# A change to a kernel

A Trainium2 kernel in raw Bass. Each change is traced through the code before it is run; then its result is given, and at the end why.

## The inputs

From the reference program:

~~~python
D_MODEL = 1024
BATCH = 1
SEQ = 256
DEPTH = 2
CHUNK = 64
Q_BLOCK = 128
N_A_LAYERS = DEPTH // 2
N_B_LAYERS = DEPTH - N_A_LAYERS
CONV_WIDTH = 31
D_FF = 4 * D_MODEL
N_HEADS = 8
QK_NOPE_DIM = 128
QK_ROPE_DIM = 64
QK_HEAD_DIM = QK_NOPE_DIM + QK_ROPE_DIM
V_HEAD_DIM = 128
Q_LORA_RANK = 384
KV_LORA_RANK = 256
ROPE_BASE = 10000.0
RMS_EPS = 1e-6
LN_EPS = 1e-5
HEAD_DIM = 64
ROPE_DIM = HEAD_DIM // 4
ROPE_THETA = 500000.0
N_FOX_HEADS = 8
N_DSA_HEADS = 8
N_MOBA_HEADS = D_MODEL // HEAD_DIM
DSA_KV_RANK = 128
DSA_NOPE_DIM = HEAD_DIM - ROPE_DIM
DSA_V_DIM = HEAD_DIM
N_IDX_HEADS = 4
IDX_DIM = 64
DSA_TOPK_MAX = 256
MOBA_BLOCK = 256
MOBA_TOPB_MAX = 3
D_FF_2 = 2816
CONV_WIDTH_2 = 3
MOBA_Q_CHUNK = 16
EPS = 1e-6
N_EVEN = (DEPTH + 1) // 2
N_ODD = DEPTH // 2
FOX_WIDTH = N_FOX_HEADS * HEAD_DIM
DSA_WIDTH = N_DSA_HEADS * HEAD_DIM
EVEN_IN_DIM = sum(EVEN_SIZES)
ODD_IN_DIM = 3 * N_MOBA_HEADS * HEAD_DIM
_drawn_inputs = setup_inputs
def setup_inputs(seed=0):
    out = dict(first_inputs(seed))
    for name, value in second_inputs(seed + 1).items():
        if name != "x":
            out[name + "_2"] = value
    return out
def setup_inputs(seed=0):
    import zlib
    import numpy as np
    out = dict(_drawn_inputs(seed))
    spreads = {}
    factors = {'conv_b_pw1': 2.865,
     'conv_ln_b': 2.749,
     'mla_q_norm_g': 3.315,
     'attn_norm_2': 8.0,
     'ffn_norm_2': 8.0,
     'final_norm_2': 2.91,
     'b_fox_f_2': 5.232,
     'g_ckv_2': 8.0,
     'w_uk_2': 2.951,
     'conv_b_2': 8.0}
    for name, (base, spread) in spreads.items():
        noise = np.random.default_rng([zlib.crc32(name.encode()), seed]).standard_normal(out[name].shape)
        drawn = base * np.exp(spread * noise) if base else spread * noise
        out[name] = __import__('jax').numpy.asarray(drawn.astype(out[name].dtype))
    for name, factor in factors.items():
        out[name] = (out[name] * factor).astype(out[name].dtype)
    return out
~~~

## The kernel

This version passes the check below. Parts that the changes do not touch are left out, as marked.

~~~python
from contextlib import ExitStack
import numpy as np
import concourse.bass as bass
from concourse import mybir
P = 128
D = 1024
T = 256
DC = D // P
TT = T // P
D_FF = 4096
FC = D_FF // P
D_FF2 = 2816
# ... lines 13 to 18 stand in the diff
MOBA_HEADS = 16
HD = 64
ROPE2 = 16
IDX_HEADS = 4
# ... lines 23 to 26 left out
SW = 256.0
SX = 4.0
SF = 1.0
INV = 1.0 / (SW * SX)
# ... lines 31 to 35 left out
RING = 4
# ... lines 37 to 39 left out
SPAN = P + T
F32 = mybir.dt.float32
F16 = mybir.dt.float16
# ... lines 43 to 45 left out
STREAM = [("pw1", 4), ("pw2", 2), ("ff1_0", 8), ("ff2_0", 8), ("kv", 1), ("dq", 1), ("ukv", 1), ("uq", 2),
          ("wo", 2), ("ff1_1", 8), ("ff2_1", 8), ("even", 6), ("oute", 2), ("up_0", 11), ("down_0", 8),
          ("odd", 6), ("outo", 2), ("up_1", 11), ("down_1", 8)]
FIRST = {}
UNITS = 0
for _name, _n in STREAM:
    FIRST[_name] = UNITS
# ... lines 53 to 57 left out
QUARTER = HALF // 4
SPREAD = {"mla": (1, 2 * FIRST["uq"] + 5, 2), "even": (0, 2 * FIRST["even"] + 12, 4), "moba": (0, 2 * FIRST["odd"] + 13, 3)}
def spread(kind, step, last):
    first, g, halves = SPREAD[kind]
# ... lines 62 to 69 stand in the diff
VCOL = {}
VCOLS = 0
# ... lines 72 to 78 stand in the diff
for _name, _n in CONSTANTS:
    CCOL[_name] = CCOLS
    CCOLS += _n
NORMS = [("mix_pre_0", DC), ("mix_post_0", DC), ("ffn_pre_0", DC), ("ffn_post_0", DC), ("mix_pre_1", DC),
# ... lines 83 to 86 left out
NORM_CHUNKS = dict(NORMS)
for _i, (_name, _n) in enumerate(NORMS):
    NORM_AT[_name] = _i
def _starts(names):
    at, found = 0, {}
# ... lines 92 to 97 left out
POSTS = ("mix_post_0", "ffn_post_0", "mix_post_1", "ffn_post_1")
SCALE_AT = _starts(["mix_pre_0", "kv_norm", "q_norm", "g_ckv"])
# ... lines 100 to 111 stand in the diff
    c = np.zeros((P, CCOLS), np.float32)
    def put(name, value):
        value = np.asarray(value, np.float32)
# ... lines 115 to 120 stand in the diff
        return np.concatenate([m[:P, :P], m[P:, :]], axis=1)
    put("mla_mask", spans(k // CHUNK <= q // CHUNK))
    put("causal", spans(k <= q))
    d = np.arange(P)
# ... lines 125 to 148 left out
def conformer_mla_fox_dsa_moba_kernel(nc, w_stream, vec_dram, const_dram, x_dram, pos_dram, out_dram):
    with ExitStack() as ctx:
        def sb(name, shape, dt=F32):
            return ctx.enter_context(nc.sbuf_tensor(name, shape, dt))
        def sem(name):
            return ctx.enter_context(nc.semaphore(name))
# ... lines 155 to 157 left out
        vec = sb("vec", [P, VCOLS])
        cst = sb("cst", [P, CCOLS])
        h = sb("h", [P, DC, T])
        m = sb("m", [P, DC, T])
        sq = sb("sq", [P, DC, T])
        xn = sb("xn", [P, DC, T])
        x_hi = sb("x_hi", [P, DC, T], F16)
        x_lo = sb("x_lo", [P, DC, T], F16)
        f_hi = sb("f_hi", [P, FC, T], F16)
        f_lo = sb("f_lo", [P, FC, T], F16)
        qT = sb("qT", [P, 12, T])
        kT = sb("kT", [P, 9, T])
        val = f_lo[:, FC // 2:, :].rearrange("p c t -> p (c t)").bitcast(F32).rearrange("p (t d) -> p t d", t=TT)
        stat = sb("stat", [P, 5, T])
        tmp = sb("tmp", [P, 4, T])
# ... lines 173 to 180 left out
        idx = sb("idx", [P, 2, SPAN])
# ... lines 182 to 186 left out
        logf_rows = sb("logf_rows", [P, TT, 32 + HEADS])
        decay_q = xn
        decay_k = sb("decay_k", [P, T])
        ckvt = sb("ckvt", [P, TT, P])
# ... lines 191 to 205 stand in the diff
            return vec[:, VCOL[name] + i:VCOL[name] + i + n]
        def k(name, n=None):
            n = n or dict(CONSTANTS)[name]
            return cst[:, CCOL[name]:CCOL[name] + n]
        loaded = sem("loaded")
        late_loaded = sem("late_loaded")
# ... lines 212 to 214 left out
        lo_split = sem("lo_split")
        squared = sem("squared")
# ... lines 217 to 229 stand in the diff
        scaled = sem("scaled")
        gains_scaled = sem("gains_scaled")
# ... lines 232 to 238 left out
        dve_step = sem("dve_step")
        h_ready = {n: sem(f"h_ready_{n}") for n in ("mix_0", "ffn_0", "mix_1", "ffn_1", "oute", "down_0",
                                                   "outo", "down_1")}
        product = {n: sem(f"{n}_product") for n, _ in STREAM}
        drained = {n: sem(f"{n}_drained") for n, _ in STREAM if n not in h_ready}
        u_product = [sem(f"u_{i}_product") for i in range(2)]
        u_drained = [sem(f"u_{i}_drained") for i in range(2)]
        for n in ("oute", "outo", "down_0", "down_1"):
            drained[n] = h_ready[n]
# ... lines 248 to 258 stand in the diff
        f_lo_ready = [sem(f"f_lo_ready_{i}") for i in range(2)]
        g_first = [sem(f"g_first_{i}") for i in range(2)]
# ... lines 261 to 310 left out
        KINDS = {
            "mla": dict(heads=HEADS, latent=HEADS, terms=mla_terms, mask=lambda hd: k("mla_mask"), pair=False,
                        scale=float(NOPE + ROPE) ** -0.5, v=lambda hd, t: val[:, t, P * hd:P * hd + P]),
# ... lines 314 to 316 left out
            "moba": dict(heads=MOBA_HEADS, latent=MOBA_HEADS, terms=moba_terms, mask=lambda hd: k("causal"), pair=True,
                         scale=HD ** -0.5, v=lambda hd, t: val[:, t, HD * hd:HD * hd + HD]),
# ... lines 319 to 339 left out
        def wait_from(engine, semaphore, value):
            if not isinstance(value, int) or value > 0:
                engine.wait_ge(semaphore, value)
        block = ctx.enter_context(nc.Block())
        @block.sync
        def _(sp):
# ... lines 346 to 352 stand in the diff
            for e in range(2):
                half = slice(HALF * e, HALF * e + HALF)
                sp.dma_start(staged[:, 0, half], w_stream[0, :, half]).then_inc((landed_early, landed[0])[e], 16)
# ... lines 356 to 361 stand in the diff
                    sp.dma_start(staged[:, u % 2:u % 2 + 1, 0:columns],
                                 w_stream[bass.ds(i * 2 + u, 1), :, 0:columns].rearrange("u p n -> p u n")).then_inc(
# ... lines 364 to 380 left out
        def _(pe):
            def weights(s, o, n):
                return w_hi[:, s, o:o + n], w_lo[:, s, o:o + n]
            def features(out, s, o, kc, xh, xl, fresh=None):
                for c in range(kc):
                    if fresh:
                        fresh(c)
                    wh, wl = weights(s, o + P * c, P)
                    pe.matmul(out, wh, xh[:, c, :], start=(c == 0), stop=False)
                    pe.matmul(out, wh, xl[:, c, :], start=False, stop=False)
                    last = pe.matmul(out, wl, xh[:, c, :], start=False, stop=(c == kc - 1))
                return last
# ... lines 393 to 414 left out
            def bank(name, n):
# ... lines 416 to 418 left out
            def arrived(g):
                pe.wait_ge(lo_split, g + 1)
# ... lines 421 to 467 left out
            def linear(name, per_unit, xh, xl, fresh=None, done=0):
                u0 = FIRST[name]
                n = 0
                for u in range(u0, u0 + dict(STREAM)[name]):
                    for j in range(per_unit):
                        if n >= done:
                            if j in (0, (per_unit + 1) // 2) or n == done:
                                arrived(2 * u + (j >= (per_unit + 1) // 2))
                            features(ps[:, bank(name, n), 0:T], u % 2, j * DC * P, DC, xh, xl,
                                     fresh if n == 0 else None).then_inc(product[name], 1)
                        n += 1
# ... lines 479 to 485 left out
            def attention(kind, start=0, stop=None, behind=None):
# ... lines 487 to 490 left out
                for i in range(start, length(kind) + BEHIND_LAG[kind] if behind else stop or length(kind)):
# ... lines 492 to 514 left out
                    if 0 <= hd < H:
# ... lines 516 to 531 left out
                        pe.matmul(o[:, P:T], spec["v"](hd, 1), pT[:, T:SPAN], start=False, stop=True).then_inc(s["out"], 1)
# ... lines 533 to 541 left out
            pe.wait_ge(dve_step, 2)
            keep_warm(7)
# ... lines 544 to 582 stand in the diff
            sums("mix_post_0")
            keep_warm(9)
            def mlp(layer):
                one, two = f"ff1_{layer}", f"ff2_{layer}"
                u0 = FIRST[one]
                def hidden_chunk(i, n):
# ... lines 589 to 591 left out
                    wait_from(pe, drained[one], i * 8 + (n + 1 - RING))
                    features(ps[:, n % RING, 0:T], (u0 + s) % 2, j * DC * P, DC, x_hi, x_lo).then_inc(product[one], 1)
# ... lines 594 to 600 left out
                pe.wait_ge(drained[one], FC - RING + 2)
                pe.sem_inc(drained[two], 2)
                u0 = FIRST[two]
                with pe.Fori(0, dict(STREAM)[two] // 2) as i:
                    for s in range(2):
                        pe.wait_ge(lo_split, i * 4 + (2 * (u0 + s) + 2))
                        pe.wait_ge(drained[two], i * 2 + (s + 1))
                        features(ps[:, s, 0:T], (u0 + s) % 2, 0, FC, f_hi, f_lo,
                                 None if s else hidden(f_lo_ready[layer], FC)).then_inc(product[two], 1)
# ... lines 610 to 616 stand in the diff
            u = FIRST["dq"]
            for j in range(3):
                if j != 1:
                    arrived(2 * u + j // 2)
                features(ps[:, 4 + j, 0:T], u % 2, j * D, DC, x_hi, x_lo,
                         None if j else lambda c: pe.wait_ge(q_in_lo, c + 1)).then_inc(product["dq"], 1)
# ... lines 623 to 832 left out
        def _(act):
# ... lines 834 to 838 left out
            def split(g):
                if g == 0:
                    act.wait_ge(landed_early, 16)
                if g < HALVES:
                    hi(g, g // 2 % 2, 16 * (g // 4 + (g > 0)), USED.get(g, HALF))
# ... lines 844 to 854 left out
            def root(name):
                late = name in LATE
                act.wait_ge(summed, NORM_AT[name] + 1)
                act.activation(stat[:, 0, :], STAT, ACT.Sqrt, bias=k("input_eps" if late else "rms_eps"),
                               scale=(INV ** -2 if late else 1.0) / (P * NORM_CHUNKS[name])).then_inc(rooted, 1)
            def begin(name, dst, ready, i, c, ahead=0):
                act.wait_ge(ready, i * 2 + (c + 1 + ahead))
                at = bass.ds(i * 2 + c, 1)
                act.activation(dst[:, at, :], h[:, at, :], ACT.Copy,
                               scale=vec[:, bass.ds(i * 2 + (VCOL["kv_in" if name == "mix_pre_1" else name] + c), 1)]
# ... lines 865 to 890 left out
            def attention(kind, start=0, stop=None):
                spec, s = KINDS[kind], A[kind]
                H, latent = spec["heads"], spec["latent"]
                for i in range(start, stop or length(kind)):
# ... lines 895 to 905 left out
                    if 0 <= hd < H:
# ... lines 907 to 909 left out
                        act.activation(probsT[:, hd % 2, :], ps[:, (6, 2)[hd % 2], 0:SPAN], ACT.Copy).then_inc(
                            s["probsT"], 1)
                    hd = i - OUT_LAG - 1
                    if latent <= hd < H:
# ... lines 914 to 916 left out
                        act.activation(tmp[:, hd % 2, :], ps[:, (7, 3)[hd % 2], 0:T], ACT.Copy).then_inc(o_lat, 1)
                    for c, b, hd in ended(kind, i):
                        if hd >= latent:
                            act.wait_ge(o_up, hd - latent + 1)
                        else:
                            act.wait_ge(s["out"], hd + 1)
# ... lines 923 to 928 stand in the diff
            for g in range(2):
                split(g)
# ... lines 931 to 988 stand in the diff
                    act.activation(xn[:, c, :], xn[:, c, :], ACT.Silu, bias=v("ln_b", c), scale=v("ln_g", c)).then_inc(
                        act_step, 1)
                if c:
                    act.wait_ge(act_step, c)
                    act.activation(x_hi[:, c - 1, :], xn[:, c - 1, :], ACT.Copy, scale=SX).then_inc(x_hi_ready, 1)
# ... lines 994 to 1142 left out
            def glu_mlp(layer, last_stage):
# ... lines 1144 to 1149 left out
                def pair(i, n, parts=(True, True)):
# ... lines 1151 to 1156 left out
                    if old:
                        act.wait_ge(u_drained[layer], i * 4 + n)
                        act.activation(f_hi[:, bass.ds(i * 4 + (n - 1), 1), :], tmp[:, 3 - j:4 - j, :], ACT.Copy,
                                       scale=SF).then_inc(p_hi_ready[layer], 1)
# ... lines 1161 to 1163 left out
                    if new:
                        act.wait_ge(drained[up], i * 4 + (n + 1))
                        wait_from(act, u_drained[layer], i * 4 + (n - 1))
                        act.activation(tmp[:, j, :], pad[:, j, 0:T], ACT.Identity,
                                       bias=vec[:, bass.ds(i * 4 + (VCOL[f"b_cv_{layer}"] + n), 1)],
                                       scale=vec[:, bass.ds(i * 4 + (VCOL[f"taps2_{layer}"] + n), 1)]).then_inc(
# ... lines 1170 to 1213 left out
            behind("outo", "ffn2_1")
            glu_mlp(1, True)
# ... lines 1216 to 1234 stand in the diff
                    pool.wait_ge(squared, at + c + 1)
                    if c > 1:
                        pool.wait_ge(pool_added, base + c - 1)
                    pool.tensor_tensor(stat[:, 4, :], sq[:, 0, :] if c == 1 else stat[:, 4, :], sq[:, c, :],
                                       ALU.add).then_inc(pool_added, 1)
            def scale_gates(layer):
                pool.wait_ge(inverted, NORM_AT[f"ffn2_{layer}"] + 1)
                with pool.Fori(0, GC // 2) as i:
                    for j in range(2):
                        pool.wait_ge(g_silu[layer], i * 2 + (j + 1))
                        pool.tensor_tensor(tmp[:, j, :], tmp[:, j, :], LATE_SCALE, ALU.mult).then_inc(g_normed[layer], 1)
# ... lines 1246 to 1254 left out
            def add_to_h(name, ready):
                for c in range(DC):
                    pool.wait_ge(m_scaled, DC * POSTS.index(name) + c + 1)
# ... lines 1258 to 1264 stand in the diff
            pool.tensor_copy(decay_q[0:HEADS, :, :], cst[0:HEADS, CCOL["pick"]:CCOL["pick"] + HEADS].unsqueeze(2).to_broadcast(
                [HEADS, HEADS, T])).then_inc(decay_rows, 1)
# ... lines 1267 to 1281 left out
        def _(dve):
            steps = [0]
            def step(ins):
                steps[0] += 1
                ins.then_inc(dve_step, 1)
                return steps[0]
            def chain(ins):
                dve.wait_ge(dve_step, step(ins))
# ... lines 1290 to 1294 left out
            def split(g):
                if g < HALVES:
                    lo(g // 2 % 2, g % 2, g + 1, USED.get(g, HALF))
# ... lines 1298 to 1312 left out
            def scale(name, src, gain, dst):
# ... lines 1314 to 1376 left out
            def quarter(g, q):
# ... lines 1378 to 1380 left out
                ins = dve.scalar_tensor_tensor(w_lo[at], staged[at], SW, w_hi[at], ALU.mult, ALU.subtract)
                if q == 3:
                    ins.then_inc(lo_split, 1)
            def attention(kind):
                spec, s = KINDS[kind], A[kind]
                H = spec["heads"]
                for i in range(length(kind) + LOW_LAG[kind]):
# ... lines 1388 to 1400 left out
                    if 0 <= hd < H:
# ... lines 1402 to 1405 left out
                        dve.reciprocal(peak[:, b, 6:8], peak[:, b, 4:6]).then_inc(s["inv"], 1)
                    for c, b, hd in ended(kind, i - LOW_LAG[kind]):
                        dve.wait_ge(s["o_hi"], c + 1)
                        dve.scalar_tensor_tensor(x_lo[:, c, :], ps[:, b, 0:T], SX, x_hi[:, c, :], ALU.mult,
                                                 ALU.subtract).then_inc(s["o_lo"], 1)
                    for g, q in spread(kind, i - 4, i == length(kind) + LOW_LAG[kind] - 1):
                        quarter(g, q)
            def angles():
                turn1 = 6.28125
                turn2 = float((np.array([2 * np.pi - 6.28125], np.float32).view(np.uint32) & np.uint32(0xFFFFF000)).view(
# ... lines 1416 to 1422 stand in the diff
                chain(dve.tensor_scalar(sq[:, 3, :], sq[:, 2, :], whole, None, ALU.subtract))
                chain(dve.scalar_tensor_tensor(sq[:, 1, :], sq[:, 3, :], -turn1, sq[:, 1, :], ALU.mult, ALU.add))
                chain(dve.scalar_tensor_tensor(sq[:, 1, :], sq[:, 3, :], -turn2, sq[:, 1, :], ALU.mult, ALU.add))
                chain(dve.scalar_tensor_tensor(sq[:, 1, :], sq[:, 3, :], -turn3, sq[:, 1, :], ALU.mult, ALU.add))
                dve.tensor_scalar(tmp[:, 0, :], sq[:, 1, :], 3.1415925, -3.1415925, ALU.min, ALU.max).then_inc(tables, 1)
                dve.wait_ge(sines, 2)
                step(dve.tensor_scalar(sin2[:], tmp[:, 2, :], k("sign2"), None, ALU.mult))
                chain(dve.tensor_tensor(cos2[:], tmp[:, 3, :], tmp[:, 3, :], ALU.mult))
                chain(dve.tensor_scalar(cos2[:], cos2[:], -2.0, 1.0, ALU.mult, ALU.add))
            dve.memset(pad[:], 0.0)
# ... lines 1433 to 1439 stand in the diff
            invert("mix_pre_0")
            split(0)
# ... lines 1442 to 1508 stand in the diff
            post("mix_post_0", "ffn_pre_0", (x_hi, x_lo))
            def mlp(layer):
# ... lines 1511 to 1515 left out
                def hidden_low(i, n):
# ... lines 1517 to 1519 left out
                    dve.scalar_tensor_tensor(f_lo[:, at, :], f, SF, f_hi[:, at, :], ALU.mult, ALU.subtract).then_inc(
# ... lines 1521 to 1770 left out
def stream_of(a):
    out = np.zeros((UNITS, P, UNIT), np.float32)
    def put(name, unit, at, blocks):
        for b in blocks:
            out[FIRST[name] + unit, :, at:at + b.shape[1]] = b
            at += b.shape[1]
    def fill(name, chunks, per_unit, first=0):
# ... lines 1778 to 1783 left out
    first, gate = woven(a["conv_w_pw1"][0])
# ... lines 1785 to 1824 left out
def vectors_of(a):
    out = np.zeros((P, VCOLS), np.float32)
    def put(name, value):
        x = np.asarray(value, np.float32).reshape(-1, P).T
        out[:, VCOL[name]:VCOL[name] + x.shape[1]] = x
    for layer in range(2):
        for name in ("mix_pre", "mix_post", "ffn_pre", "ffn_post"):
            put(f"{name}_{layer}", a[f"{name}_g"][layer])
        put(f"attn_{layer}", a["attn_norm_2"][layer])
# ... lines 1834 to 1845 stand in the diff
    out[:, VCOL["w_uv2"]:VCOL["w_uv2"] + HEADS * HD] = a["w_uv_2"][0].reshape(P, HEADS * HD)
    return out
def kernel(**inputs):
# ... lines 1849 to 1859 left out
    args = [nc.dram_tensor(n, x.shape, mybir.dt.from_np(x.dtype), kind="ExternalInput").ap() for n, x in arrays.items()]
    args.append(nc.dram_tensor("out", (P, DC, T), F32, kind="ExternalOutput").ap())
# ... lines 1862 to 1864 left out
~~~

## The check

Each version is built for the chip and then run in the instruction-level simulator with its race detector on. The run must end, and the outputs must be finite and agree with the reference within bounds. A version can fail by a data race, a semaphore race, a deadlock, NaN or inf, wrong values, a read of memory that it has not written, or a refusal by the build. The simulator fills memory that was never written with NaN and refuses most reads of bytes that still belong to an earlier tile.

## Change 1, to the kernel above

~~~diff
--- before.py
+++ after.py
@@ -13,6 +13,11 @@
 GC = D_FF2 // P
 TAPS = 31
 TAPS2 = 3
+TAP_SET = 4
+BAND = P // TAP_SET
+TAP_STEPS = -(-TAPS // TAP_SET)
+SHIFTED = T + TAP_SET * (TAP_STEPS - 1)
+PADDED = 288
 HEADS = 8
 NOPE, ROPE = 128, 64
 Q_RANK, KV_RANK = 384, 256
@@ -62,8 +67,9 @@
     n = step - first
     return [(g + q // 4, q % 4) for q in range(max(n, 0), 4 * halves if last else min(n + 1, 4 * halves))]
 SCALED_GAINS = ("ffn_pre_0", "mix_pre_1", "kv_in", "ffn_pre_1", "attn_0", "ffn2_0", "attn_1", "ffn2_1")
-VECTORS = [*((_name, DC) for _name in SCALED_GAINS), ("mix_pre_0", DC), ("mix_post_0", DC), ("mix_post_1", DC),
-           ("ffn_post_0", DC), ("ffn_post_1", DC), ("b_pw1", 2 * DC), ("taps", TAPS * DC),
+VECTORS = [("conv_taps", TAP_STEPS * DC * 4), *((_name, DC) for _name in SCALED_GAINS), ("mix_pre_0", DC), ("mix_post_0", DC),
+           ("mix_post_1", DC),
+           ("ffn_post_0", DC), ("ffn_post_1", DC), ("b_pw1", 2 * DC),
            ("b_dw", DC), ("ln_g", DC), ("ln_b", DC), ("b_pw2", DC), ("q_norm", Q_RANK // P), ("kv_norm", KV_RANK // P),
            ("final", DC), ("g_ckv", 1), ("taps2_0", TAPS2 * GC), ("taps2_1", TAPS2 * GC), ("b_cv_0", GC),
            ("b_cv_1", GC), ("b_fox", HEADS), ("w_uk2", 4 * P), ("w_uv2", HEADS * HD)]
@@ -72,7 +78,7 @@
 for _name, _n in VECTORS:
     VCOL[_name] = VCOLS
     VCOLS += _n
-CONSTANTS = [("ident", P), ("ones", P), ("rms_eps", 1), ("input_eps", 1), ("ln_eps", 1), ("mla_mask", SPAN),
+CONSTANTS = [("ident", P), ("ones", P), ("band", BAND), ("shares", 1), ("rms_eps", 1), ("input_eps", 1), ("ln_eps", 1), ("mla_mask", SPAN),
              ("causal", SPAN), ("swap", P), ("swap2", P), ("cos", T), ("sin", T), ("upto", TT * T), ("pick", HEADS), ("freq2", 1), ("sign2", 1)]
 CCOL = {}
 CCOLS = 0
@@ -100,12 +106,7 @@
 SQUARE_AT = _starts(["mix_pre_0", "ffn_pre_0", "mix_pre_1", "kv_norm", "q_norm", "ffn_pre_1", "attn_0", "g_ckv", "ffn2_0",
                      "attn_1", "ffn2_1"])
 ADDED_AT = _starts(["mix_post_0", "ffn_post_0", "mix_post_1", "ffn_post_1", "final"])
-CONV_VECTOR = (0, 2, 4)
-CONV_POOL = (1, 6)
-CONV_TENSOR = (3, 5, 7)
-SHARED = {CONV_TENSOR[-1]: 9, CONV_POOL[-1]: 5}
-TENSOR_TAPS = TAPS * len(CONV_TENSOR) - SHARED[CONV_TENSOR[-1]]
-POOL_TAPS = (TAPS - 1) * len(CONV_POOL) - SHARED[CONV_POOL[-1]]
+VECTOR_BANDS = 3
 SPLIT_AT = _starts(["mix_pre_0", "layer_norm", "ffn_pre_0", "mix_pre_1", "kv_norm", "q_norm", "ffn_pre_1", "attn_0",
                     "ffn2_0", "attn_1", "ffn2_1"])
 def constants():
@@ -115,6 +116,8 @@
         c[:value.shape[0], CCOL[name]:CCOL[name] + value.shape[1]] = value
     put("ident", np.eye(P))
     put("ones", np.ones((P, P)))
+    put("shares", np.full((P, 1), 1.0 / BAND))
+    put("band", np.arange(P)[:, None] % BAND == np.arange(BAND)[None, :])
     q, k = np.arange(T)[:, None], np.arange(T)[None, :]
     def spans(allowed):
         m = np.where(allowed, 0.0, MASKED)
@@ -191,15 +194,14 @@
         late_col = sb("late_col", [P, TT])
         LATE_SCALE = stat[:, 2, :]
         g_in = (f_hi[:, FC - DC:FC], f_lo[:, FC - DC:FC])
-        u_pad = f_hi[:].rearrange("p c t -> p (c t)").bitcast(F32)[:, 0:DC * (TAPS - 1 + T)].rearrange(
-            "p (c t) -> p c t", c=DC)
+        u_rows = qT[:].rearrange("p c t -> p (c t)")[:, 0:4 * PADDED].rearrange("p (s n) -> p s n", s=4)
         conv = xn
-        diags = [f_lo[:].rearrange("p c t -> p (c t)").bitcast(F32), qT[:].rearrange("p c t -> p (c t)")]
-        DIAGS = (FC * T // 2 + 12 * T) // P
-        def diagonal(n):
-            n %= DIAGS
-            first = FC * T // 2 // P
-            return diags[0][:, P * n:P * n + P] if n < first else diags[1][:, P * (n - first):P * (n - first) + P]
+        banded = [b[:].rearrange("p c t -> p (c t)").rearrange("p (n b) -> p n b", b=BAND) for b in (f_hi, f_lo)]
+        tap_parts = idx[:].rearrange("p a n -> p (a n)").bitcast(F16)[:, 0:2 * TAP_STEPS * DC * TAP_SET].rearrange(
+            "p (e n) -> p e n", e=2)
+        shifted = kT[:].rearrange("p c t -> p (c t)").bitcast(F16)[:, 0:4 * TAP_SET * SHIFTED].rearrange(
+            "p (b e g n) -> p b e g n", b=2, e=2, g=TAP_SET)
+        by_token = sb("by_token", [P, 12])
         ps = ctx.enter_context(nc.psum_tensor("ps", [P, 8, 512], F32))
         STAT = ps[:, 7, 0:T]
         def v(name, i=0, n=1):
@@ -217,13 +219,15 @@
         m_squared = sem("m_squared")
         m_added = sem("m_added")
         x_loaded = sem("x_loaded")
+        taps_split = sem("taps_split")
+        dve_banded = sem("dve_banded")
+        pool_banded = sem("pool_banded")
+        copies = sem("copies")
+        shift_hi = sem("shift_hi")
+        shift_lo = sem("shift_lo")
         conv_product = sem("conv_product")
-        conv_added = sem("conv_added")
-        conv_started = sem("conv_started")
-        pool_diag = sem("pool_diag")
-        act_diag = sem("act_diag")
-        diag_used = sem("diag_used")
         conv_drained = sem("conv_drained")
+        last_conv = sem("last_conv")
         summed = sem("summed")
         inverted = sem("inverted")
         rooted = sem("rooted")
@@ -248,11 +252,10 @@
         out_written = sem("out_written")
         stored = sem("stored")
         glu = sem("glu")
-        conv_ready = sem("conv_ready")
         ln_summed = sem("ln_summed")
+        ln_step = sem("ln_step")
+        ln_rows = sem("ln_rows")
         ln_centred = sem("ln_centred")
-        ln_squared = sem("ln_squared")
-        ln_inverted = sem("ln_inverted")
         ln_rooted = sem("ln_rooted")
         ln_scaled = sem("ln_scaled")
         f_hi_ready = [sem(f"f_hi_ready_{i}") for i in range(2)]
@@ -346,7 +349,8 @@
             sp.dma_start(h[:], x_dram).then_inc(x_loaded, 16)
             early = CCOL["mla_mask"]
             sp.dma_start(cst[:, 0:early], const_dram[:, 0:early]).then_inc(loaded, 16)
-            sp.dma_start(vec[:], vec_dram).then_inc(loaded, 16)
+            small = VCOL["w_uk2"]
+            sp.dma_start(vec[:, 0:small], vec_dram[:, 0:small]).then_inc(loaded, 16)
             def load(u, s):
                 sp.dma_start(staged[:, s:s + 1, :], w_stream[bass.ds(u, 1)].rearrange("u p n -> p u n")).then_inc(
                     landed[s], 16)
@@ -356,6 +360,7 @@
             load(1, 1)
             sp.dma_start(cst[:, early:], const_dram[:, early:]).then_inc(late_loaded, 16)
             sp.dma_start(posi[:], pos_dram).then_inc(late_loaded, 16)
+            sp.dma_start(vec[:, small:], vec_dram[:, small:]).then_inc(late_loaded, 16)
             def stream(first, end, columns):
                 def unit(i, u):
                     sp.wait_ge(lo_split, i * 4 + (2 * u - 2))
@@ -544,39 +549,79 @@
             pe.wait_ge(loaded, 32)
             sums("mix_pre_0")
             keep_warm(8)
+            u0 = FIRST["pw1"]
+            def gate_or_value(n):
+                if n % 2 == 0:
+                    arrived(2 * u0 + n // 2)
+                if n >= 3:
+                    pe.wait_ge(drained["pw1"], n - 2)
+                features(ps[:, n % 3, 0:T], (u0 + n // 4) % 2, n % 4 * DC * P, DC, x_hi, x_lo).then_inc(product["pw1"], 1)
+            def copy_rows(j):
+                pe.wait_ge(glu, j + 1)
+                for r in range(2):
+                    if j:
+                        pe.wait_ge(shift_lo, 2 * j - 1 + r)
+                    for tap in range(TAP_SET):
+                        for g in (2 * r, 2 * r + 1):
+                            at = slice(BAND * g, BAND * g + BAND)
+                            last = pe.matmul(ps[BAND * tap:BAND * tap + BAND, 4 + g, 0:SHIFTED], cst[at, BAND * g:BAND * g + BAND],
+                                             u_rows[at, j % 4, tap:tap + SHIFTED], start=True, stop=True)
+                    last.then_inc(copies, 1)
+            def convolve(j):
+                if j < VECTOR_BANDS:
+                    pe.wait_ge(dve_banded, 2 * (j + 1))
+                else:
+                    pe.wait_ge(pool_banded, 2 * (j + 1 - VECTOR_BANDS))
+                pe.wait_ge(shift_lo, 2 * j + 2)
+                if j:
+                    pe.wait_ge(conv_drained, 2 * j - 1)
+                for step in range(TAP_STEPS):
+                    for e, (w, x) in enumerate(((0, 0), (0, 1), (1, 0))):
+                        for g in range(TAP_SET):
+                            last = pe.matmul(ps[BAND * g:BAND * g + BAND, 3, 0:T], banded[w][:, (j * TAP_SET + g) * TAP_STEPS + step, :],
+                                             shifted[:, j % 2, x, g, TAP_SET * step:TAP_SET * step + T],
+                                             start=(step == 0 and e == 0), stop=(step == TAP_STEPS - 1 and e == 2))
+                last.then_inc(conv_product, 1)
+            def sum_bands(chunks):
+                for c in chunks:
+                    pe.wait_ge(conv_drained, 2 * c + 2)
+                for b in range(2):
+                    for c in chunks:
+                        g = c % TAP_SET
+                        last = pe.matmul(ps[BAND * g:BAND * g + BAND, b, 0:T], k("ones", BAND), (conv, sq)[b][:, c, :],
+                                         start=(c < TAP_SET), stop=(c >= TAP_SET or c == TAP_SET - 1))
+                return last
             together("pw1", 2, x_hi, x_lo, normed("mix_pre_0"))
-            linear("pw1", 4, x_hi, x_lo, done=2)
-            def mean(chunks, ends=False):
-                for n, c in enumerate(chunks):
-                    if c in CONV_VECTOR:
-                        pe.wait_ge(conv_ready, CONV_VECTOR.index(c) + 1)
-                    elif c in SHARED:
-                        pe.wait_ge(conv_ready, len(CONV_VECTOR) + 1 + list(SHARED).index(c))
-                    elif c in CONV_POOL:
-                        pe.wait_ge(conv_added, (CONV_POOL.index(c) + 1) * (TAPS - 1))
-                    else:
-                        pe.wait_ge(conv_drained, CONV_TENSOR.index(c) + 1)
-                    last = pe.matmul(STAT, k("ones"), conv[:, c, :], start=(c == 1), stop=(ends and n == len(chunks) - 1))
-                if ends:
-                    last.then_inc(ln_summed, 1)
-            for q, c in enumerate(CONV_TENSOR):
-                pe.wait_ge(glu, c + 1)
-                count = min(TAPS, TENSOR_TAPS - TAPS * q)
-                for tap in range(count):
-                    n = TAPS * q + tap
-                    if n < DIAGS:
-                        pe.wait_ge(pool_diag, n + 1)
-                    else:
-                        pe.wait_ge(act_diag, n - DIAGS + 1)
-                    pe.matmul(ps[:, 4 + q, 0:T], diagonal(n), u_pad[:, c, tap:tap + T], start=(tap == 0),
-                              stop=(tap == count - 1)).then_inc(diag_used, 1)
-                if q == 1:
-                    mean((1, 3, 0, 2))
-            mean((5, 4, 7, 6), True)
-            for c in range(DC):
-                pe.wait_ge(ln_squared, c + 1)
-                last = pe.matmul(STAT, k("ones"), sq[:, c, :], start=(c == 0), stop=(c == DC - 1))
+            for j in range(1, DC):
+                gate_or_value(2 * j)
+                copy_rows(j - 1)
+                gate_or_value(2 * j + 1)
+                convolve(j - 1)
+            copy_rows(DC - 1)
+            sum_bands(range(0, 4))
+            sum_bands(range(4, 6))
+            convolve(DC - 1)
+            sum_bands(range(6, 7)).then_inc(ln_summed, 1)
+            pe.wait_ge(ln_rooted, 1)
+            for b in range(2):
+                for t in range(TT):
+                    pe.matmul(ps[:, 4 + TT * b + t, 0:1], tmp[:, b, P * t:P * t + P], cst[:, CCOL["shares"]:CCOL["shares"] + 1],
+                              start=True, stop=False)
+            pe.wait_ge(last_conv, 2)
+            for b in range(2):
+                for t in range(TT):
+                    last = pe.matmul(ps[:, 4 + TT * b + t, 0:1], (conv, sq)[b][:, DC - 1, P * t:P * t + P], k("ones", 1),
+                                     start=False, stop=True)
             last.then_inc(ln_summed, 1)
+            def rows_of(at, bank):
+                for t in range(TT):
+                    last = pe.matmul(ps[:, bank, P * t:P * t + P], by_token[:, at + t:at + t + 1].to_broadcast([P, P]),
+                                     k("ident"), start=True, stop=True)
+                return last
+            pe.wait_ge(ln_step, 1)
+            rows_of(0, 2).then_inc(ln_rows, 1)
+            pe.wait_ge(ln_step, 3)
+            rows_of(8, 3).then_inc(ln_rows, 1)
             keep_warm(9)
             together("pw2", 3, x_hi, x_lo, normed("layer_norm"))
             linear("pw2", 4, x_hi, x_lo, done=3)
@@ -610,7 +655,7 @@
                 sums(f"ffn_post_{layer}")
                 keep_warm(9)
             mlp(0)
-            pe.wait_ge(late_loaded, 32)
+            pe.wait_ge(late_loaded, 48)
             together("kv", 2, f_hi, f_lo, begun("mix_pre_1"))
             add_square("mix_pre_1", DC - 1)
             linear("kv", 3, f_hi, f_lo, done=2)
@@ -923,6 +968,8 @@
                         act.activation(x_hi[:, c, :], ps[:, b, 0:T], ACT.Copy, scale=SX).then_inc(s["o_hi"], 1)
                     for g, q in spread(kind, i, False):
                         quarter(g, q)
+            act.wait_ge(loaded, 32)
+            act.activation(tap_parts[:, 0, :], v("conv_taps", 0, TAP_STEPS * DC * TAP_SET), ACT.Copy, scale=SW).then_inc(taps_split, 1)
             act.wait_ge(x_loaded, 16)
             squares("mix_pre_0", h, lambda c: None)
             root("mix_pre_0")
@@ -931,58 +978,44 @@
             his("mix_pre_0", x_hi)
             for g in range(2, 4):
                 split(g)
-            act.wait_ge(loaded, 32)
-            todo = [(c, tap) for c in CONV_POOL for tap in range(TAPS - SHARED.get(c, 0))]
-            def taps(count, chunks):
-                for _ in range(count):
-                    if not todo or todo[0][0] >= chunks:
-                        return
-                    c, tap = todo.pop(0)
-                    if tap == 0:
-                        act.wait_ge(glu, c + 1)
-                        act.activation(conv[:, c, :], u_pad[:, c, 0:T], ACT.Identity, bias=v("b_dw", c),
-                                       scale=v("taps", c)).then_inc(conv_started, 1)
-                        continue
-                    n = CONV_POOL.index(c) * (TAPS - 1) + tap - 1
-                    if n >= 4:
-                        act.wait_ge(conv_added, n - 3)
-                    act.activation(tmp[:, n % 4, :], u_pad[:, c, tap:tap + T], ACT.Copy,
-                                   scale=v("taps", DC * tap + c)).then_inc(conv_product, 1)
             u0 = FIRST["pw1"]
+            def shift(j):
+                for r in range(2):
+                    act.wait_ge(copies, 2 * j + r + 1)
+                    if j >= 2:
+                        act.wait_ge(conv_product, j - 1)
+                    act.activation(shifted[:, j % 2, 0, 2 * r:2 * r + 2, :], ps[:, 4 + 2 * r:6 + 2 * r, 0:SHIFTED], ACT.Copy,
+                                   scale=SX).then_inc(shift_hi, 1)
+            def convolved(j):
+                act.wait_ge(conv_product, j + 1)
+                act.activation(conv[:, j, :], ps[:, 3, 0:T], ACT.Identity, bias=v("b_dw", j), scale=INV).then_inc(
+                    conv_drained, 1)
+                act.wait_ge(conv_drained, 2 * j + 1)
+                act.activation(sq[:, j, :], conv[:, j, :], ACT.Square).then_inc(conv_drained, 1)
             for j in range(DC):
                 act.wait_ge(product["pw1"], 2 * j + 1)
                 if j >= 2:
                     act.wait_ge(glu, j - 1)
-                act.activation(m[:, 2 * (j % 2), :], ps[:, 2 * j % RING, 0:T], ACT.Sigmoid, bias=v("b_pw1", DC + j),
+                act.activation(m[:, 2 * (j % 2), :], ps[:, 2 * j % 3, 0:T], ACT.Sigmoid, bias=v("b_pw1", DC + j),
                                scale=INV).then_inc(drained["pw1"], 1)
+                if j:
+                    shift(j - 1)
                 act.wait_ge(product["pw1"], 2 * j + 2)
-                act.activation(m[:, 2 * (j % 2) + 1, :], ps[:, (2 * j + 1) % RING, 0:T], ACT.Identity,
+                act.activation(m[:, 2 * (j % 2) + 1, :], ps[:, (2 * j + 1) % 3, 0:T], ACT.Identity,
                                bias=v("b_pw1", j), scale=INV).then_inc(drained["pw1"], 1)
-                split(2 * u0 + j + 4)
-                if j:
-                    taps(4, j)
-            made = DIAGS
-            for q, c in enumerate(CONV_TENSOR):
-                while made < min(TAPS * (q + 2) + DIAGS // 2, TENSOR_TAPS):
-                    act.wait_ge(diag_used, made - DIAGS + 1)
-                    act.activation(diagonal(made), k("ident"), ACT.Copy,
-                                   scale=v("taps", DC * (made % TAPS) + CONV_TENSOR[made // TAPS])).then_inc(act_diag, 1)
-                    made += 1
-                    if made % 2:
-                        taps(1, DC)
-                if q == len(CONV_TENSOR) - 1:
-                    taps(TAPS * len(CONV_POOL), DC)
-                    break
-                if q:
-                    taps(6, DC)
-                act.wait_ge(diag_used, TAPS * (q + 1))
-                act.activation(conv[:, c, :], ps[:, 4 + q, 0:T], ACT.Identity, bias=v("b_dw", c)).then_inc(
-                    conv_drained, 1)
-            for c in range(DC):
-                act.wait_ge(ln_centred, c + 1)
-                act.activation(sq[:, c, :], conv[:, c, :], ACT.Square).then_inc(ln_squared, 1)
-            act.wait_ge(ln_summed, 2)
-            act.activation(stat[:, 2, :], STAT, ACT.Sqrt, bias=k("ln_eps"), scale=1.0 / D).then_inc(ln_rooted, 1)
+                if j < DC - 1:
+                    split(2 * u0 + j + 4)
+                    if j:
+                        convolved(j - 1)
+            shift(DC - 1)
+            convolved(DC - 2)
+            split(2 * u0 + DC + 3)
+            act.wait_ge(conv_product, DC)
+            act.activation(sq[:, DC - 1, :], ps[:, 3, 0:T], ACT.Square, bias=v("b_dw", DC - 1), scale=INV).then_inc(last_conv, 1)
+            act.wait_ge(ln_summed, 1)
+            act.activation(tmp[:, 0:2, :], ps[:, 0:2, 0:T], ACT.Copy).then_inc(ln_rooted, 1)
+            act.wait_ge(ln_step, 2)
+            act.activation(by_token[:, 6:8], by_token[:, 4:6], ACT.Sqrt, bias=k("ln_eps")).then_inc(ln_rooted, 1)
             for c in range(DC + 1):
                 if c < DC:
                     act.wait_ge(ln_scaled, c + 1)
@@ -1216,19 +1249,13 @@
             root("final")
         @block.gpsimd
         def _(pool):
-            pool.wait_ge(loaded, 32)
-            for n in range(DIAGS):
-                pool.tensor_scalar(diagonal(n), k("ident"), v("taps", DC * (n % TAPS) + CONV_TENSOR[n // TAPS]), None,
-                                   ALU.mult).then_inc(pool_diag, 1)
-            n = 0
-            for q, c in enumerate(CONV_POOL):
-                pool.wait_ge(conv_started, q + 1)
-                for tap in range(1, TAPS - SHARED.get(c, 0)):
-                    pool.wait_ge(conv_product, n + 1)
-                    if tap > 1:
-                        pool.wait_ge(conv_added, n)
-                    pool.tensor_tensor(conv[:, c, :], conv[:, c, :], tmp[:, n % 4, :], ALU.add).then_inc(conv_added, 1)
-                    n += 1
+            pool.wait_ge(taps_split, 2)
+            n = TAP_STEPS * TAP_SET
+            for c in range(VECTOR_BANDS, DC):
+                for e in range(2):
+                    pool.tensor_tensor(banded[e][:, n * c:n * c + n, :], k("band").unsqueeze(1).to_broadcast([P, n, BAND]),
+                                       tap_parts[:, e, n * c:n * c + n].unsqueeze(2).to_broadcast([P, n, BAND]),
+                                       ALU.mult).then_inc(pool_banded, 1)
             def add_squares(name):
                 base, at = (DC - 1) * LATE_ADDED.index(name), SQUARE_AT[name]
                 for c in range(1, DC):
@@ -1258,7 +1285,7 @@
                     pool.tensor_tensor(h[:, c, :], h[:, c, :], m[:, c, :], ALU.add).then_inc(h_ready[ready], 1)
             add_to_h("mix_post_0", "mix_0")
             add_to_h("ffn_post_0", "ffn_0")
-            pool.wait_ge(late_loaded, 32)
+            pool.wait_ge(late_loaded, 48)
             pool.wait_ge(x_lo_ready, SPLIT_AT["q_norm"] + Q_RANK // P)
             pool.memset(decay_q[:], 0.0).then_inc(decay_rows, 1)
             pool.wait_ge(decay_rows, 1)
@@ -1416,7 +1443,7 @@
                     np.float32)[0])
                 turn3 = float(np.float32(2 * np.pi - 6.28125 - turn2))
                 whole = 1.5 * 2.0 ** 23
-                dve.wait_ge(late_loaded, 32)
+                dve.wait_ge(late_loaded, 48)
                 chain(dve.tensor_copy(sq[:, 0, :], posi[:]))
                 chain(dve.tensor_scalar(sq[:, 1, :], sq[:, 0, :], k("freq2"), None, ALU.mult))
                 chain(dve.tensor_scalar(sq[:, 2, :], sq[:, 1, :], float(1.0 / (2 * np.pi)), whole, ALU.mult, ALU.add))
@@ -1433,7 +1460,17 @@
             dve.memset(logf_rows[:], 0.0)
             chain(dve.memset(decay_k[:], 0.0))
             step(dve.memset(decay_k[32:DECAY, :], 1.0))
-            step(dve.memset(u_pad, 0.0))
+            step(dve.memset(u_rows, 0.0))
+            dve.wait_ge(taps_split, 1)
+            dve.scalar_tensor_tensor(tap_parts[:, 1, :], v("conv_taps", 0, TAP_STEPS * DC * TAP_SET), SW, tap_parts[:, 0, :],
+                                     ALU.mult, ALU.subtract).then_inc(taps_split, 1)
+            dve.wait_ge(taps_split, 2)
+            n = TAP_STEPS * TAP_SET
+            for c in range(VECTOR_BANDS):
+                for e in range(2):
+                    dve.tensor_tensor(banded[e][:, n * c:n * c + n, :], k("band").unsqueeze(1).to_broadcast([P, n, BAND]),
+                                      tap_parts[:, e, n * c:n * c + n].unsqueeze(2).to_broadcast([P, n, BAND]),
+                                      ALU.mult).then_inc(dve_banded, 1)
             dve.wait_ge(loaded, 32)
             at = slice(VCOL[SCALED_GAINS[0]], VCOL[SCALED_GAINS[-1]] + DC)
             dve.tensor_scalar(vec[:, at], vec[:, at], SX, None, ALU.mult).then_inc(gains_scaled, 1)
@@ -1442,67 +1479,51 @@
             scale("mix_pre_0", h, "mix_pre_0", (x_hi, x_lo))
             for g in range(1, 4):
                 split(g)
-            share = m[:, 4, :]
-            lanes, waiting, behind_tap = [], [*CONV_VECTOR, *SHARED], {}
-            def taps(count, chunks):
-                for _ in range(count):
-                    while len(lanes) < 2 and waiting and waiting[0] < chunks:
-                        c = waiting.pop(0)
-                        lanes.append([c, TAPS - SHARED[c] if c in SHARED else 0])
-                    if not lanes:
-                        return
-                    c, tap = lanes[0]
-                    at = share if c == CONV_POOL[-1] else conv[:, c, :]
-                    if c not in behind_tap:
-                        dve.wait_ge(glu, c + 1)
-                        taken = u_pad[:, c, tap:tap + T]
-                        behind_tap[c] = step(
-                            dve.tensor_scalar(at, taken, v("taps", DC * tap + c), None, ALU.mult) if at is share else
-                            dve.tensor_scalar(at, taken, v("taps", DC * tap + c), v("b_dw", c), ALU.mult, ALU.add))
-                    else:
-                        dve.wait_ge(dve_step, behind_tap[c])
-                        ins = dve.scalar_tensor_tensor(at, u_pad[:, c, tap:tap + T], v("taps", DC * tap + c), at, ALU.mult,
-                                                       ALU.add)
-                        if tap < TAPS - 1 or c not in CONV_VECTOR:
-                            behind_tap[c] = step(ins)
-                        else:
-                            ins.then_inc(conv_ready, 1)
-                    lanes[0][1] += 1
-                    if tap == TAPS - 1:
-                        lanes.pop(0)
-                    else:
-                        lanes.append(lanes.pop(0))
             u0 = FIRST["pw1"]
+            def shift(j):
+                for r in range(2):
+                    dve.wait_ge(shift_hi, 2 * j + r + 1)
+                    dve.scalar_tensor_tensor(shifted[:, j % 2, 1, 2 * r:2 * r + 2, :], ps[:, 4 + 2 * r:6 + 2 * r, 0:SHIFTED], SX,
+                                             shifted[:, j % 2, 0, 2 * r:2 * r + 2, :], ALU.mult, ALU.subtract).then_inc(
+                        shift_lo, 1)
             for j in range(DC):
+                if j:
+                    shift(j - 1)
                 dve.wait_ge(drained["pw1"], 2 * j + 2)
-                dve.tensor_tensor(u_pad[:, j, TAPS - 1:TAPS - 1 + T], m[:, 2 * (j % 2), :], m[:, 2 * (j % 2) + 1, :],
+                if j >= 4:
+                    dve.wait_ge(copies, 2 * (j - 3))
+                dve.tensor_tensor(u_rows[:, j % 4, TAPS - 1:TAPS - 1 + T], m[:, 2 * (j % 2), :], m[:, 2 * (j % 2) + 1, :],
                                   ALU.mult).then_inc(glu, 1)
-                split(2 * u0 + j + 4)
-                if j:
-                    taps(7, j)
-            taps(TAPS * DC, DC)
-            dve.wait_ge(dve_step, max(behind_tap.values()))
-            dve.wait_ge(diag_used, TENSOR_TAPS)
-            c = CONV_TENSOR[-1]
-            dve.tensor_tensor(conv[:, c, :], conv[:, c, :], ps[:, 4 + len(CONV_TENSOR) - 1, 0:T], ALU.add).then_inc(
-                conv_ready, 1)
-            dve.wait_ge(conv_added, POOL_TAPS)
-            c = CONV_POOL[-1]
-            dve.tensor_tensor(conv[:, c, :], conv[:, c, :], share, ALU.add).then_inc(conv_ready, 1)
-            dve.wait_ge(ln_summed, 1)
-            dve.wait_ge(conv_ready, len(CONV_VECTOR) + len(SHARED))
-            chain(dve.tensor_scalar(stat[:, 0, :], STAT, 1.0 / D, None, ALU.mult))
-            for c in range(DC):
-                dve.tensor_tensor(conv[:, c, :], conv[:, c, :], stat[:, 0, :], ALU.subtract).then_inc(ln_centred, 1)
-            dve.wait_ge(ln_rooted, 1)
-            dve.reciprocal(stat[:, 1, :], stat[:, 2, :]).then_inc(ln_inverted, 1)
-            dve.wait_ge(ln_inverted, 1)
-            dve.wait_ge(ln_centred, DC)
+                if j < DC - 1:
+                    split(2 * u0 + j + 4)
+            shift(DC - 1)
+            dve.wait_ge(conv_product, DC)
+            c = DC - 1
+            dve.tensor_scalar(conv[:, c, :], ps[:, 3, 0:T], INV, v("b_dw", c), ALU.mult, ALU.add).then_inc(last_conv, 1)
+            dve.wait_ge(ln_summed, 2)
+            dve.tensor_scalar(by_token[:, 0:2], ps[:, 4:6, 0], 1.0 / D, None, ALU.mult).then_inc(ln_step, 1)
+            dve.wait_ge(ln_step, 1)
+            chain(dve.tensor_tensor(by_token[:, 2:4], by_token[:, 0:2], by_token[:, 0:2], ALU.mult))
+            chain(dve.scalar_tensor_tensor(by_token[:, 10:12], ps[:, 6:8, 0], 1.0 / D, by_token[:, 2:4], ALU.mult, ALU.subtract))
+            dve.tensor_scalar(by_token[:, 4:6], by_token[:, 10:12], 0.0, None, ALU.max).then_inc(ln_step, 1)
+            def centre(c):
+                dve.tensor_tensor(conv[:, c, :], conv[:, c, :], ps[:, 2, 0:T], ALU.subtract).then_inc(ln_centred, 1)
+            dve.wait_ge(ln_rows, 1)
+            centre(0)
+            dve.wait_ge(ln_rooted, 2)
+            dve.reciprocal(by_token[:, 8:10], by_token[:, 6:8]).then_inc(ln_step, 1)
+            centre(1)
+            centre(2)
+            dve.wait_ge(ln_rows, 2)
             for c in range(DC + 3):
                 if c < DC:
-                    dve.tensor_tensor(conv[:, c, :], conv[:, c, :], stat[:, 1, :], ALU.mult).then_inc(ln_scaled, 1)
+                    dve.wait_ge(ln_centred, c + 1)
+                    dve.tensor_tensor(conv[:, c, :], conv[:, c, :], ps[:, 3, 0:T], ALU.mult).then_inc(ln_scaled, 1)
+                if c + 3 < DC:
+                    centre(c + 3)
                 if c >= 3:
                     x_lows("layer_norm", c - 3, (x_hi, x_lo))
+            split(2 * u0 + DC + 3)
             into_m("pw2", "mix_post_0")
             invert("mix_post_0")
             dve.wait_ge(gains_scaled, 1)
@@ -1834,12 +1855,17 @@
         put(f"ffn2_{layer}", a["ffn_norm_2"][layer])
         put(f"taps2_{layer}", a["conv_w_2"][layer])
         put(f"b_cv_{layer}", a["conv_b_2"][layer])
-    for name, value in (("b_pw1", a["conv_b_pw1"]), ("taps", a["conv_w_dw"]), ("b_dw", a["conv_b_dw"]),
+    for name, value in (("b_pw1", a["conv_b_pw1"]), ("b_dw", a["conv_b_dw"]),
                         ("ln_g", a["conv_ln_g"]), ("ln_b", a["conv_ln_b"]), ("b_pw2", a["conv_b_pw2"]),
                         ("q_norm", a["mla_q_norm_g"]), ("kv_in", a["kv_in_g"]), ("kv_norm", a["kv_norm_g"]),
                         ("final", a["final_norm_2"]), ("g_ckv", a["g_ckv_2"])):
         put(name, value)
     out[:, VCOL["b_fox"]:VCOL["b_fox"] + HEADS] = a["b_fox_f_2"][0]
+    taps = np.zeros((TAP_STEPS * TAP_SET, D), np.float32)
+    taps[:TAPS] = a["conv_w_dw"][0]
+    n = TAP_STEPS * DC * TAP_SET
+    out[:, VCOL["conv_taps"]:VCOL["conv_taps"] + n] = taps.reshape(
+        TAP_STEPS, TAP_SET, DC, TAP_SET, BAND).transpose(1, 4, 2, 3, 0).reshape(P, n)
     uk = np.zeros((HEADS, HD, P), np.float32)
     uk[:, ROPE2:, :] = a["w_uk_2"][0].transpose(1, 2, 0)
     out[:, VCOL["w_uk2"]:VCOL["w_uk2"] + 4 * P] = uk.reshape(4, P, P).transpose(1, 0, 2).reshape(P, 4 * P)
~~~

### Trace

1. Hunks in order.
- Constants: TAP_SET=4, BAND=32, TAP_STEPS=8, SHIFTED=284, PADDED=288.
- VECTORS: `conv_taps` (256 columns) goes first and `taps` (248) goes. CONSTANTS gain `band` and `shares`.
- Buffers: `u_rows` over qT, `banded` over f_hi/f_lo, `tap_parts` over idx, `shifted` over kT, and a new `by_token`.
- Semaphores: `taps_split`, `dve_banded`, `pool_banded`, `copies`, `shift_hi`, `shift_lo`, `last_conv`, `ln_step`, `ln_rows`.
- SP: `vec` is loaded in two parts, and `late_loaded` now totals 48.
- PE: pw1 uses banks 0-2, convolution bank 3, copies banks 4-7, sums banks 0-1, token sums banks 4-7, rows banks 2-3.
- ACT: tap split, shift, convolved, last square, sum copy, sqrt.
- Pool: bands 3-7. DVE: bands 0-2, shift, gated product, layer norm, late split. Host: tap packing.

2. Do the views fit? `u_rows` needs 4*288=1152 of 3072 words. `tap_parts` needs 512 of 1536 halves. `shifted` needs 4*4*284=4544 of 4608 halves. `banded` has 8192/32=256 blocks, and the last index (7*4+3)*8+7 is 255. All fit.

3. Is the convolution mapping right? The host transposes to (tap, band, chunk, group, step), so partition 32*tap+b and column 32c+8g+step hold tap 4*step+tap. The copy puts u[32g+b, tap+x] on partition 32*tap+b of bank 4+g. `convolve` reads x=4*step+t, giving u at 4*step+tap+t. The band mask keeps b, so the output is channel 32g+b. The largest read is column 3+28+255=286. `dve.memset(u_rows, 0.0)` covers columns up to 287, and the product fills 30 to 285. The scale SW*SX is undone by INV. The mapping closes.

4. Are the tiled PE writes legal? In `copy_rows` row tile g always writes bank 4+g and the column tile is the tap, so two row tiles never share a bank. In `convolve` K=128 and the four groups write four quadrants of bank 3, each with its own start. The Trainium skill's PSUM page puts the cleared region at bank by quadrant, so no start clears another group's bits. In `sum_bands`, c=0..3 start quadrants 0..3 and c=4,5,6 accumulate in quadrants 0,1,2. Chunk 7 joins later through the token sums. This closes.

5. Taps and loading. ACT waits `loaded` 32 and raises `taps_split` to 1. DVE waits 1, writes the low part and raises it to 2. DVE and Pool both wait 2 before banding. DVE makes chunks 0-2 (`dve_banded` 2,4,6); Pool makes 3-7 (2 to 10), and `convolve(7)` waits 10. The gain scaling starts at `SCALED_GAINS[0]`, after `conv_taps`, so no tap is overwritten. The printed late waits become 48; readers of `w_uk2` are left out.

6. pw1 by hand. `gate_or_value(3)` takes bank 0 and waits drained 1. n=8 takes bank 2 and waits 6, the drain of n=5. n=15 takes bank 0 and waits 13, the drain of n=12. The weight half is n//2, matching two blocks per half. ACT's `split(j+4)` follows product 2j+2 and DVE's follows drained 2j+2, so the reused half has been consumed.

7. First, middle and last trips for deadlock.
- PE j=1: block 2, `copy_rows(0)` on `glu` 1, block 3, `convolve(0)` on `shift_lo` 2. ACT reaches `shift(0)` after block 2, then DVE shifts, then ACT drains. No cycle.
- j=4: `copy_rows(3)` waits `glu` 4 and `shift_lo` 5, 6. ACT `shift(3)` waits `conv_product` 2. Both are earlier work.
- End: `copy_rows(7)` waits `glu` 8. The first sums wait `conv_drained` 8 and 12, supplied by `convolved(5)`. ACT then runs `shift(7)` and `convolved(6)`. `convolve(7)` waits 13 and `shift_lo` 16. The last band sum waits 14. All are reachable.

8. Could the sums in bank 0 meet ACT's read of block 15? `copy_rows(7)` waited `glu` 8, and DVE issued that only after `drained["pw1"]` 16. This closes. Is `shifted` overwritten early? ACT `shift(j)` waits `conv_product` j-1, the end of `convolve(j-2)`, and DVE follows through `shift_hi`. This closes too.

9. Banks 4-7 under `shift`: ACT reads a pair and raises `shift_hi`; DVE waits `shift_hi` 2j+r+1 before reading that pair; PE waits `shift_lo` before rewriting it. The three engines are ordered.

10. Bank 3 at chunk 7. ACT: `act.wait_ge(conv_product, DC)`, then `act.activation(sq[:, DC - 1, :], ps[:, 3, 0:T], ACT.Square, ...)`. DVE: `dve.wait_ge(conv_product, DC)`, then `dve.tensor_scalar(conv[:, c, :], ps[:, 3, 0:T], INV, ...)`. Does anything order these reads? DVE's previous work is `shift(7)`, and ACT's are `convolved(6)` and `split(11)`. Neither waits on the other's result. Both raise `last_conv`, which only PE waits on (2), so it separates neither read from the other. The Trainium skill's PSUM page says ScalarE and VectorE reading one bank and quadrant together collide, reads against reads included, and nothing arbitrates. Both reads cover all four quadrants. They are unordered.

11. For chunks 0-6 this does not arise: ACT reads bank 3 once and squares `conv` from SBUF. The parallel read is particular to the last chunk. `last_conv` itself is sound, since 2 needs both increments.

12. Layer norm values. Copied band sums weighted by 1/32 over 128 partitions, plus chunk 7 with weight one, give the full sum. Mean, square, variance, clamp, sqrt and reciprocal use separate `by_token` columns with waits between them. `rows_of` gives out[m,n]=by_token[n]. Values close.

13. Do the rows stay intact? `centre(7)` reads bank 2 at loop trip 4, after `x_lows` of chunk 0 at trip 3. PE may then be in `together("pw2", 3, ...)`. If `together` writes bank 2, its first matmul would overwrite the mean. The body of `together` and the bank of `keep_warm` are left out, so this stays open and carries no finding.

14. DVE's late `split(11)` precedes `into_m("pw2")`, so PE's wait for `lo_split` 12 can be met. SP's load of unit 6 needs only 10. No deadlock.

15. Weighing. Addressing, arithmetic and counts hold. The fault that the printed lines show is the unordered ACT and DVE access to bank 3 at chunk 7. The forecast is a PSUM bank conflict; the doubt is whether the detector reports two reads.

Verdict before the run: it fails with a data race (chance of passing: 45 in 100).

### Result

The version failed with a data race.

~~~text
PsumBankConflict: PSUM bank conflict (core 0): Activation READ(ps) and the earlier DVE READ(ps) both use PSUM bank 3, partitions 0-31, and nothing orders them: the earlier instruction is DVE instruction #66 and engine Activation is only synchronized with DVE instructions through #65.
Prior Instruction I-9833 : DVE TensorScalarPtr wait:S[conv_product]>=8 out=[dt.float32@xn_set+1792:[[2048, 128], [1, 256]]] in=[dt.float32@ps_set+1536:[[4096, 128], [1, 256]], 0.0009765625, dt.float32@vec_set+383:[[1630, 128], [1, 1]]] op0=AluOpType.mult reverse0=False op1=AluOpType.add reverse1=False apply_transpose=False is_tensor_scalar_addr=False is_scalar_tensor_tensor=False is_tensor_tensor_scan=False negate_second_output=False  update:S[last_conv]++1
Current Instruction I-7610 : ACT Activation wait:S[conv_product]>=8 out=[dt.float32@sq_set+1792:[[2048, 128], [1, 256]]] in=[dt.float32@ps_set+1536:[[4096, 128], [1, 256]], dt.float32@vec_set+383:[[1630, 128], [1, 1]], 0.0009765625, 0] func=ActivationFunctionType.Square  update:S[last_conv]++1
~~~

## Trying a fix

Step 10 found this. The conflict on bank 3 is between its two chunk 7 reads: DVE instruction #66 and the ACT Square, both waiting only for `conv_product` 8. ACT is synchronized with DVE only through #65. Waiting for the first `last_conv` increment supplies the missing order.

~~~diff
--- before.py
+++ after.py
@@ -1012,4 +1012,5 @@
             split(2 * u0 + DC + 3)
             act.wait_ge(conv_product, DC)
+            act.wait_ge(last_conv, 1)
             act.activation(sq[:, DC - 1, :], ps[:, 3, 0:T], ACT.Square, bias=v("b_dw", DC - 1), scale=INV).then_inc(last_conv, 1)
             act.wait_ge(ln_summed, 1)
~~~

ACT now squares only after DVE has read bank 3. DVE alone supplies `last_conv` 1 and needs nothing that ACT issues later, so no cycle appears; ACT still supplies 2 for PE. The risk left is a hidden second fault: `centre(7)` reads bank 2 while `together("pw2", 3, ...)` may already write it, depending on its left-out body, or `keep_warm` may touch a row bank. The one added wait should otherwise suffice. Chance of passing: 80 in 100.

The patched version failed with a data race.

~~~text
PsumBankConflict: PSUM bank conflict (core 0): PE WRITE(ps) and the earlier DVE READ(ps) both use PSUM bank 2, partitions 0-31, and nothing orders them: the earlier instruction is DVE instruction #85 and engine PE is only synchronized with DVE instructions through #83. Two engines may not access one 2048-byte PSUM bank within the same 32-partition quadrant at the same time, reads included and whether or not their bytes overlap (here partitions 0-127 on DVE and 0-127 on PE): the bank is one single-ported RAM per partition and the hardware does not arbitrate. On trn2 the NEFF runs to completion and NRT reports TRAINIUM_NC_ERROR_TYPE_PSUM_COLLISION (NRT_EXEC_COMPLETED_WITH_ERR, code 1004), a colliding read can return corrupted data and a colliding Activation or DVE write is mostly dropped; measured for every pairing of a PE write, an Activation read or write and a DVE read or write in one block, clean across quadrants and across banks. Order the two with a semaphore wait, or put them on different banks. (neuron-cc's scheduler fences such pairs, in a pass concourse does not run; Tile ser
~~~

### A second try, on top of the first

The first fault is gone: the run passed bank 3's pair of reads, and a fault that it had hidden shows. The message is cut at the end. Counting on from DVE #66, the last-chunk `tensor_scalar`, `x_lows` of chunk 0 is #83 and `centre(7)` is #85. `centre(7)` runs at loop trip 4 and still reads the mean in bank 2. The writing PE instruction is not printed; it is likely in `together("pw2", 3, ...)`, whose first chunk needs only `x_lows` of chunk 0. `rows_of(0, 2)`, put in by the change, set this off. PE must know that all eight `centre` reads are over, which `ln_centred` 8 says. Waiting there leaves banks and sums alone. Bank 3 likely needs nothing: its pw2 block follows `x_lows(7)`, issued after the last `ln_scaled`.

~~~diff
--- before.py
+++ after.py
@@ -624,4 +624,5 @@
             rows_of(8, 3).then_inc(ln_rows, 1)
             keep_warm(9)
+            pe.wait_ge(ln_centred, DC)
             together("pw2", 3, x_hi, x_lo, normed("layer_norm"))
             linear("pw2", 4, x_hi, x_lo, done=3)
~~~

PE cannot start the three pw2 blocks until `centre(7)` has read bank 2. `ln_centred` reaches exactly 8, and DVE gets there through ACT's work and rows that PE has already issued, so no cycle arises. The risk is that the left-out `together` gives one of the three blocks bank 3, still read for `ln_scaled`, or that a later left-out part holds another fault. Chance of passing: 82 in 100.

The patched version passed the check.

The passing run confirms both waits together, though not on a chip. The second run showed the first cured its conflict. The pair cures both faults. ACT's square now follows DVE's read, as bank 3 requires. The `ln_centred` wait gives up an overlap: it holds all three first pw2 blocks, although the conflict shown was on bank 2 alone. The second message does not print the PE instruction, and the bodies of `together`, `normed` and `bank` are left out, so placing that write in the first pw2 blocks is an inference. The account of bank 3 is a guess at the left-out `bank`. The pass fits both. No other place shows a fault.

## Why change 1 failed

The rule, in the message and on the Trainium skill's PSUM page, is that no two of TensorE, ScalarE and VectorE may touch one bank and quadrant together, reads included. Before the change each convolution sum in banks 4 to 6 had one reading engine.

The second fault falls under the same rule: PE may not write a bank until VectorE's last read of it is over. A wait that covers only the first chunk's split does not say that, because the last chunk's `centre` still reads the mean. Before the change the mean lay in `stat[:, 0, :]` and the scale in `stat[:, 1, :]`, both SBUF, so a pw2 block could not meet them in PSUM.

A chip would be harmed if the accesses overlap: the page measured error 1004 and mostly wrong data for colliding readers. This kernel was not run there.

The trace in hindsight. The forecast was right. Step 10 decided it, by setting the two `conv_product` waits side by side and finding that `last_conv` reaches only PE. Step 11 showed why chunks 0 to 6 are safe: ACT alone reads the bank and squares from SBUF. The result settles step 15's doubt: the checker does report two reads. Step 13 left open whether PE could write bank 2 under the mean, since the body of `together` is left out. The run of the first try settled that: PE's write to bank 2 was unordered against `centre(7)`, so the version held a second fault that the first had hidden. The patched version orders both pairs.

To carry over. When a change splits the drain of one PSUM bank and quadrant between ScalarE and VectorE, check that a semaphore orders one read after the other; a shared producer wait and a shared counter read only by a third engine do not. When it leaves a row in PSUM for a loop over chunks, check that the next write to that bank waits for the last chunk's read, not the first's.
